# A change to a kernel

A Trainium2 kernel in raw Bass. Each change is traced through the code before it is run; then its result is given, and at the end why.

## The inputs

From the reference program:

~~~python
D_MODEL = 1024
BATCH = 1
SEQ = 1024
DEPTH = 1
CHUNK = 64
Q_BLOCK = 128
PLE_DIM = 256
D_FF = 4 * D_MODEL
EPS = 1e-6
GLA_HEADS = 4
GLA_DK = D_MODEL // 16
GLA_DV = D_MODEL // 8
GLA_GATE_RANK = 16
GLA_TAU = 16.0
GLA_WIDTH = GLA_HEADS * GLA_DV
MLA_HEADS = 8
MLA_NOPE = 64
MLA_ROPE = 32
MLA_V = 64
MLA_QK = MLA_NOPE + MLA_ROPE
MLA_Q_RANK = 256
MLA_KV_RANK = 128
MLA_WIDTH = MLA_HEADS * MLA_V
ROPE_THETA = 10000.0
D_MIX = GLA_WIDTH + MLA_WIDTH
IN_SPLITS = (GLA_HEADS * GLA_DK, GLA_HEADS * GLA_DK, GLA_WIDTH, GLA_GATE_RANK,
             GLA_WIDTH, MLA_Q_RANK, MLA_KV_RANK, MLA_ROPE)
D_IN = (GLA_HEADS * GLA_DK * 2 + GLA_WIDTH * 2 + GLA_GATE_RANK
        + MLA_Q_RANK + MLA_KV_RANK + MLA_ROPE)
CTX_LEN = 256
GRID_W = 64
N_MIXERS = 3
N_ATTN = (DEPTH + 2) // N_MIXERS
N_FNET = (DEPTH + 1) // N_MIXERS
N_RWKV = DEPTH // N_MIXERS
NORM_EPS = 1e-6
DA_HEADS = 8
DA_HEAD_DIM = D_MODEL // DA_HEADS // 2
ROPE_BASE = 10000.0
SUBLN_EPS = 1e-5
FN_GROUPS = 8
def setup_inputs(seed=0):
    out = dict(first_inputs(seed))
    for name, value in second_inputs(seed + 1).items():
        if name != "x":
            out[name + "_2"] = value
    return out
def setup_inputs(seed=0):
    import zlib
    import numpy as np
    out = dict(_drawn_inputs(seed))
    spreads = {}
    factors = {'gla_gate_b': 3.049,
     'mla_q_norm': 7.237,
     'mla_kv_norm': 3.843,
     'qk_norm_q': 6.832,
     'qk_norm_k': 6.745,
     'ple_norm': 4.795,
     'b_ple_gate': 4.874,
     'ctx_2': 8.0,
     'c_ctx_2': 7.507,
     'norm_gain_2': 8.0,
     'ada_b_2': 8.0,
     'final_gain_2': 7.722,
     'da_lam_q_2': 8.0,
     'da_lam_k_2': 8.0,
     'da_subln_gain_2': 22.15}
    for name, (base, spread) in spreads.items():
        noise = np.random.default_rng([zlib.crc32(name.encode()), seed]).standard_normal(out[name].shape)
        drawn = base * np.exp(spread * noise) if base else spread * noise
        out[name] = jnp.asarray(drawn.astype(out[name].dtype))
    for name, factor in factors.items():
        out[name] = (out[name] * factor).astype(out[name].dtype)
    return out
~~~

## The kernel

This version passes the check below. Parts that the changes do not touch are left out, as marked.

~~~python
from contextlib import ExitStack
import concourse.bass as bass
from concourse import mybir
F32 = mybir.dt.float32
F32R = mybir.dt.float32r
I32 = mybir.dt.int32
ALU = mybir.AluOpType
ACT = mybir.ActivationFunctionType
AX = mybir.AxisListType
P = 128
S = 1024
D = 1024
TT = S // P
KT = D // P
NCOL = 512
HALVES = S // NCOL
CTX = 256
CT = CTX // P
EPS = 1e-6
GH, GDK, GDV, GR = 4, 64, 128, 16
MH, MNOPE, MROPE, MV, MQK = 8, 64, 32, 64, 96
MQR, MKVR = 256, 128
DH, DD = 8, 64
D_FF = 4096
LAMBDA_INIT = 0.2
SLOTS = 4
RING = 4
class Tiles:
    def __init__(self):
        self.halves = [None, None]
    def __getitem__(self, at):
        rows, k, cols = at
        half, i = divmod(k, KT // 2)
        return self.halves[half][rows, i, cols]
class Chip:
# ... lines 36 to 40 left out
    def sb(self, name, shape, dt=F32, ctx=None, side=None):
        return (ctx or self.ctx).enter_context(self.nc.sbuf_tensor(name, shape, dt, side=side))
    def hold_x(self, name, ctx, halves=(0, 1)):
        for i in halves:
            self.Xhi.halves[i] = self.sb(f"{name}_hi{i}", [P, KT // 2, S], F32R, ctx)
            self.Xlo.halves[i] = self.sb(f"{name}_lo{i}", [P, KT // 2, S], F32R, ctx)
    def hold_latent(self, ctx):
        self.q_hi, self.q_lo, self.k_hi, self.k_lo = (
            self.sb(f"ma_{x}", [rows, 2, S], F32R, ctx) for x, rows in (("q_hi", MQK), ("q_lo", MQK + 1),
                                                                      ("k_hi", MQK + 1), ("k_lo", MQK)))
        self.qk_loaded = [self.sem(f"ma_qk_loaded{i}", ctx) for i in range(2)]
    def load_latent(self, sp, d, h):
        for place, src in ((self.q_hi[:, h % 2], d["mqk_hi"][0, h]), (self.k_hi[0:MQK, h % 2], d["mqk_hi"][1, h]),
                           (self.k_lo[:, h % 2], d["mqk_lo"][1, h]), (self.q_lo[0:MQK, h % 2], d["mqk_lo"][0, h])):
            sp.dma_start(place.bitcast(F32), src).then_inc(self.qk_loaded[h % 2], 16)
    def place_differential(self):
        keys = S + CTX
        with ExitStack() as ctx:
            sb = lambda name, shape, dt=F32: self.sb("da_" + name, shape, dt, ctx)
            sb("sums_place", [P, DH * TT, 2])
            prob, aT_lo = sb("prob", [P, 4, 2, keys]), sb("aT_lo", [P, 2, keys // P, 2 * P], F32R)
            low_score, inv, ratio = sb("low_score", [P, DH * TT, 2]), sb("inv", [P, DH * TT]), sb("ratio", [P, DH * TT])
            lam_in, lam_prod = sb("lam_in", [P, 2, 2, DD]), sb("lam_prod", [P, 2, DD])
# ... lines 64 to 88 stand in the diff
            sp.dma_start(place[:].bitcast(F32), src).then_inc(signal, 16)
    def banks(self, name, ctx, n=8):
        return [ctx.enter_context(self.nc.psum_tensor(f"{name}{i}", [P, NCOL], F32)) for i in range(n)]
    def sem(self, name, ctx):
        s = self.nc.alloc_semaphore(name)
        self.used.append(s)
        return s
    def renew_semaphores(self):
# ... lines 97 to 112 left out
    c.sums = c.sb("sums", [P, TT])
# ... lines 114 to 128 left out
class Weights:
    def __init__(self, chip, name, ctx, groups, done=None):
# ... lines 131 to 133 left out
        self.hi = c.sb(f"{name}_w_hi", [P, 2, KT, NCOL], F32R, ctx=ctx)
        self.lo = c.sb(f"{name}_w_lo", [P, 2, KT, NCOL], F32R, ctx=ctx)
# ... lines 136 to 140 left out
        self.chunks = [(g, k, ap) for g, aps in enumerate(groups) for k, ap in enumerate(aps)]
# ... lines 142 to 149 left out
        at = 0
# ... lines 151 to 154 left out
    def _loads(self, n):
        return sum(len(ap) if isinstance(ap, list) else 1 for m, (_, _, ap) in enumerate(self.chunks[:n + 1])
# ... lines 157 to 160 left out
    def split_hi(self, act, n):
# ... lines 162 to 166 left out
        self.nc.scalar.activation(self.hi[:, g % 2, k, 0:w], self.stage[:, n % SLOTS, 0:w], ACT.Copy)\
# ... lines 168 to 171 left out
    def split_lo_chunk(self, pool, n):
# ... lines 173 to 175 left out
        self.nc.gpsimd.tensor_tensor(self.lo[:, g % 2, k, 0:w], self.stage[:, n % SLOTS, 0:w],
                                     self.hi[:, g % 2, k, 0:w].bitcast(F32), ALU.subtract)\
# ... lines 178 to 181 left out
def product(nc, out, terms, cols, last_inc=None, ready=None):
    n = 0
    total = 3 * len(terms)
    for t, ((ah, al), (bh, bl)) in enumerate(terms):
# ... lines 186 to 193 left out
class GlaFirst:
# ... lines 195 to 198 left out
    def __init__(self, chip, ctx):
        c = chip
        self.c, self.nc = c, c.nc
        sb = lambda n, s, dt=F32: c.sb("gf_" + n, s, dt, ctx=ctx, side="right")
# ... lines 203 to 206 left out
        self.glowT = sb("glowT", [GR, S])
# ... lines 208 to 220 left out
        (self.loaded, self.qk_loaded, self.reset_ready, self.gl_turned, self.gl_ready, self.pre_ready, self.mag_ready,
         self.low_ready, self.ln_ready, self.b_ready, self.diff_ready, self.exp_ready, self.q_used, self.k_used,
         self.act_done, self.dve_done, self.cond_loaded, self.cond_zero, self.cond_ready) = (
            sem(x) for x in ("loaded", "qk_loaded", "reset_ready", "gl_turned", "gl_ready", "pre_ready", "mag_ready",
                             "low_ready", "ln_ready", "b_ready", "diff_ready", "exp_ready", "q_used", "k_used",
                             "act_done", "dve_done", "cond_loaded", "cond_zero", "cond_ready"))
    def difference(self, slot, block_len, ref, sign=1):
# ... lines 228 to 230 left out
        return self.nc.vector.tensor_tensor(o, bb, rr, ALU.subtract) if sign > 0 else \
            self.nc.vector.tensor_tensor(o, rr, bb, ALU.subtract)
# ... lines 233 to 247 left out
    def logarithm(self, act, bank):
# ... lines 249 to 251 left out
        self.nc.scalar.activation(self.mag[:], self.mag[:], ACT.Exp, scale=-1.0).then_inc(self.act_done, 1)
        act.wait_ge(self.act_done, 1)
        self.nc.scalar.activation(self.mag[:], self.mag[:], ACT.Ln, bias=1.0).then_inc(self.ln_ready, 1)
    def level(self, act, i):
# ... lines 256 to 261 left out
        self.nc.scalar.activation(self.expo[:, i % 2], self.diff[:, i % 2], ACT.Exp, scale=-1.0 / self.TAU)\
            .then_inc(self.exp_ready, 1)
    def both_signs(self, act):
# ... lines 265 to 269 left out
        self.nc.scalar.activation(self.expn[:], self.diff[:, 1], ACT.Exp, scale=-1.0 / self.TAU).then_inc(self.exp_ready, 1)
    def across(self, act):
        act.wait_ge(self.q_used, 3)
        act.wait_ge(self.k_used, 3)
        self.nc.scalar.activation(self.expo[:, 0], self.b[:], ACT.Exp, scale=1.0 / self.TAU).then_inc(self.exp_ready, 1)
# ... lines 275 to 278 left out
    def decayed_query(self, dve, i, need, src):
        dve.wait_ge(self.exp_ready, need)
        self.nc.vector.tensor_tensor(self.qs[:, i], self.q[:, 0], src, ALU.mult).then_inc(self.q_used, 1)
    def decayed_key(self, pool, i, need, src):
        pool.wait_ge(self.exp_ready, need)
        self.nc.gpsimd.tensor_tensor(self.ks[:, i], self.k[:, 0], src, ALU.mult).then_inc(self.k_used, 1)
    def running_sum(self, dve, bank):
# ... lines 286 to 291 left out
        nc.vector.tensor_tensor(self.low[:], self.low[:], self.mag[:], ALU.subtract).then_inc(self.dve_done, 1)
# ... lines 293 to 315 left out
def project_and_prepare(nc, chip, a, d, first):
# ... lines 317 to 345 left out
    with ExitStack() as ctx:
        sb = lambda n, s, dt=F32: c.sb("pp_" + n, s, dt, ctx=ctx)
# ... lines 348 to 350 left out
        at = TT * ZW
# ... lines 352 to 355 left out
        with ExitStack() as early:
            rows = c.sb("pp_rows", [P, 4, D], ctx=early)
# ... lines 358 to 377 left out
        v_lo = sb("v_lo", [P, MH, MV], F32R)
# ... lines 379 to 381 left out
        v_hi = sb("v_hi", [P, MH, MV], F32R)
# ... lines 383 to 392 left out
        z_loaded = [sem(f"z_loaded{i}") for i in range(SLOTS)]
# ... lines 394 to 444 left out
        def _(sp):
            def load_z(k):
# ... lines 447 to 449 left out
                sp.dma_start(stage[:, k % SLOTS, 0:GR], w_in[r, g_low:g_r]).then_inc(z_loaded[k % SLOTS], 16)
                sp.dma_start(stage[:, k % SLOTS, GR:ZW], w_in[r, c_q:c_q + ZW - GR]).then_inc(z_loaded[k % SLOTS], 16)
# ... lines 452 to 455 left out
            def load_x(t):
                if t >= 4:
                    sp.wait_ge(x_scaled, t - 3)
                sp.dma_start(rows[:, t % 4], a["x"][0, t * P:(t + 1) * P, :]).then_inc(x_loaded[t], 16)
# ... lines 460 to 474 left out
            for n, place in enumerate(u_rows):
                load_x(4 + n)
                sp.dma_start(w_f[:, n, 0:place.shape[1]], place).then_inc(u_loaded[n], 16)
# ... lines 478 to 486 left out
            def store_values(t):
                sp.wait_ge(v_lo_ready, t + 1)
                sp.dma_start(d["mv_hi"][:, t].rearrange("h p v -> p h v"), v_hi[:].bitcast(F32)).then_inc(v_out, 16)
                sp.dma_start(d["mv_lo"][:, t].rearrange("h p v -> p h v"), v_lo[:].bitcast(F32)).then_inc(v_out, 16)
# ... lines 491 to 497 left out
            for s in range(STEPS + 1):
# ... lines 499 to 513 left out
                if s == LOAD_FIRST:
# ... lines 515 to 518 left out
                    for place, at in ((first.q, 0), (first.k, 2)):
                        sp.dma_start(place, d["gqk"][at:at + 2, :, 0:NCOL].rearrange("k p s -> p k s"))\
                            .then_inc(first.qk_loaded, 16)
            sp.wait_ge(norm_gains_loaded, 64)
            sp.wait_ge(first.qk_loaded, 32)
            first.latent_stored = (q_out, 64 * TT), (v_out, 32 * TT)
        @block.gpsimd
        def _(pool):
# ... lines 527 to 586 left out
            pool.wait_ge(first.qk_loaded, 32)
# ... lines 588 to 594 left out
        def _(act):
            def split_hi(g, k):
                raw, arrived, count = staged(g, k)
                act.wait_ge(arrived, count)
# ... lines 599 to 604 left out
            def store(n):
                _, held, place = result(n)
                act.wait_ge(copied, n + 1)
                act.dma_start(place, held).then_inc(stored[n % RING], 16)
# ... lines 609 to 738 left out
        def _(dve):
# ... lines 740 to 752 left out
            def latents_low(t):
                dve.wait_ge(c_hi, 3 * t + 3)
                for j in range(3):
                    nc.vector.scalar_tensor_tensor(
                        out=cT_lo[:, t % 2, j, :], in0=c_bank[:, j * P:(j + 1) * P], scalar=gc[:, j:j + 1],
                        in1=cT_hi[:, t % 2, j, :].bitcast(F32), op0=ALU.mult, op1=ALU.subtract).then_inc(c_lo, 1)
# ... lines 759 to 780 left out
            def sums_of(t):
                b = t % 2
                dve.wait_ge(squares, 4 * t + 2)
                nc.vector.tensor_reduce(out=ssh[:, b, 0], in_=junk[:, 0:768].rearrange("p (h n) -> p h n", h=MH),
                                        op=ALU.add, axis=AX.X).then_inc(dve_step, 1)
# ... lines 786 to 814 left out
            def rope(t, q):
# ... lines 816 to 827 left out
                nc.vector.tensor_tensor(x1, rop[:, b, 0], rop[:, b, 1], ALU.subtract).then_inc(roped, 1)
                nc.vector.tensor_tensor(x2, rop[:, b, 2], rop[:, b, 3], ALU.add).then_inc(roped, 1)
            def low(t, m):
                q, g = divmod(m, 2)
                dve.wait_ge(hi_ready, 4 * t + m + 1)
                nc.vector.tensor_tensor(qk_lo[:, q, 4 * g:4 * g + 4, :],
                                        head_bank(t, m)[0:MQK].rearrange("p (h n) -> p h n", h=4),
                                        qk_hi[:, q, 4 * g:4 * g + 4, :].bitcast(F32), ALU.subtract).then_inc(lo_ready, 1)
# ... lines 836 to 839 left out
            def x_low(t, b):
                dve.wait_ge(x_hi_ready, 2 * t + b + 1)
                nc.vector.tensor_tensor(c.Xlo.halves[b][:, :, tok_of(t)],
                                        x_bank(t, b)[:].rearrange("p (j n) -> p j n", j=4),
                                        c.Xhi.halves[b][:, :, tok_of(t)].bitcast(F32), ALU.subtract).then_inc(x_lo_ready, 1)
# ... lines 845 to 865 left out
            for t in range(TT + 1):
# ... lines 867 to 883 left out
                if t == TT - 1:
                    dve.wait_ge(first.qk_loaded, 32)
# ... lines 886 to 1004 left out
def gated_linear_attention(nc, chip, a, d, first):
# ... lines 1006 to 1014 left out
    with ExitStack() as ctx:
        sb = lambda n, s, dt=F32: c.sb("gla_" + n, s, dt, ctx=ctx)
# ... lines 1017 to 1035 left out
        on = sb("on", [P, 2, CH, 2 * GDV])
# ... lines 1037 to 1047 left out
        qk_loaded = [first.qk_loaded, sem("qk_loaded1")]
# ... lines 1049 to 1053 left out
        scored, st_ready, st_used = sem("scored"), sem("st_ready"), sem("st_used")
# ... lines 1055 to 1073 left out
        def _(sp):
            def load_tokens(place, name, part, signal):
                t = parts[part]
                sp.dma_start(place[:, t], d[name][t].rearrange("t p n -> p t n")).then_inc(signal[part], 16)
# ... lines 1078 to 1084 left out
            for stored, count in first.latent_stored:
                sp.wait_ge(stored, count)
            def load_second():
                sp.dma_start(q[1][:], d["gqk"][0:2, :, second].rearrange("k p s -> p k s")).then_inc(qk_loaded[1], 16)
                sp.dma_start(k[1][:], d["gqk"][2:4, :, second].rearrange("k p s -> p k s")).then_inc(qk_loaded[1], 16)
# ... lines 1090 to 1115 left out
        def _(pool):
# ... lines 1117 to 1122 left out
            def prep(u, part):
                h, p = UNITS[u]
                kk = k[h][:, p]
                pool.wait_ge(qk_loaded[h], 32)
                if u >= 2 and part == 1:
                    pool.wait_ge(st_used, 2 * CH * (u - 1))
                for need, src, dst in ((), ((1, expo[:, 0], 0), (2, expo[:, 1], 1)), ((3, expo[:, 0], 2), (5, expn[:], 3)),
                                       ((7, expo[:, 1], 4),))[part]:
                    pool.wait_ge(exp_ready, 7 * u + need)
                    nc.gpsimd.tensor_tensor(ks[u % 2][:, dst], kk, src, ALU.mult).then_inc(k_used, 1)
# ... lines 1133 to 1143 left out
        def _(act):
# ... lines 1145 to 1187 left out
            def keys(n):
# ... lines 1189 to 1225 left out
        def _(dve):
# ... lines 1227 to 1280 left out
            def advance(n):
# ... lines 1282 to 1285 left out
                for hd in range(2):
                    rows, cols = slice(64 * hd, 64 * hd + 64), slice(GDV * hd, GDV * (hd + 1))
# ... lines 1288 to 1294 left out
                nc.vector.tensor_reduce(out=o_ss[:], in_=o_sq[:].rearrange("p (h n) -> p h n", h=2), op=ALU.add,
                                        axis=AX.X).then_inc(o_summed, 1)
# ... lines 1297 to 1324 left out
            nc.vector.tensor_reduce(out=pick[:], in_=c.ident[:].rearrange("p (j c) -> p c j", c=32)[:, 0:2, :], op=ALU.add,
                                    axis=AX.X).then_inc(pick_ready, 1)
# ... lines 1327 to 1349 left out
        def _(pe):
# ... lines 1351 to 1358 left out
            def scores(n):
                u, i = divmod(n, CH)
                par = u % 2
                tok = slice(i * P, (i + 1) * P)
# ... lines 1363 to 1370 left out
                for lv, at, n_s, ahead, n_t in BLOCKS:
                    at_s, at_t = i * P + at, i * P + at + ahead
                    for hd in range(2):
                        rows = slice(64 * hd, 64 * hd + 64)
# ... lines 1375 to 1377 left out
                        if (lv, at, n_s, ahead, n_t) == BLOCKS[-1]:
                            last.then_inc(scored, 1)
            def outputs(n):
# ... lines 1381 to 1383 left out
                tok = slice(i * P, (i + 1) * P)
# ... lines 1385 to 1396 left out
                nc.tensor.matmul(ob[:, 0:2 * GDV], qs[par][:, NQ, tok], state[:, p], start=True, stop=True,
                                 skip_group_check=True)
                for hd in range(2):
                    m = 2 * n + hd
                    pe.wait_ge(st_ready, m + 1)
                    last = nc.tensor.matmul(ob[:, GDV * hd:GDV * (hd + 1)], st[:, m % 4],
                                            vv[:, GDV * hd:GDV * (hd + 1)], start=False, stop=True,
                                            skip_group_check=True)
# ... lines 1405 to 1418 left out
            def modulate(g):
# ... lines 1420 to 1422 left out
                for half in range(2):
                    m = 2 * g + half
                    pe.wait_ge(ada_w_loaded[m % 4], 16 * (m // 4 + 1))
                    for j in range(KT // 2):
                        last = nc.tensor.matmul(banks[7][32 * j:32 * j + 32, :], cond[:, half * (KT // 2) + j, :],
                                                ada_w[:, m % 4, j], start=(half == 0), stop=(half == 1),
                                                skip_group_check=True)
# ... lines 1430 to 1451 left out
def latent_attention(nc, chip, a, d):
    c = chip
    HEADS_OUT = GH * GDV // P
    QT = S // P
# ... lines 1456 to 1475 left out
        for base, place, keys in ((W, 0, QT - r), (0, QT - r, r + 2)):
# ... lines 1477 to 1481 left out
    with ExitStack() as ctx:
        sb = lambda n, s, dt=F32: c.sb("ma_" + n, s, dt, ctx=ctx)
        sem = lambda n: c.sem("ma_" + n, ctx)
        sb("qk_place", [P, 4, 2, S])
        q_hi, q_lo, k_hi, k_lo, qk_loaded = c.q_hi, c.q_lo, c.k_hi, c.k_lo, c.qk_loaded
# ... lines 1487 to 1490 left out
        low_score, sums, inv = (sb(x, [P, U, 2]) for x in ("low_score", "sums", "inv"))
# ... lines 1492 to 1497 left out
        mask_ready, mask_copied, scored, low_score_ready, exp_ready = (
            sem(x) for x in ("mask_ready", "mask_copied", "scored", "low_score_ready", "exp_ready"))
# ... lines 1500 to 1515 left out
        def _(sp):
            for h in range(MH):
                if h >= 2:
                    sp.wait_ge(scored, 2 * PER * (h - 1))
# ... lines 1520 to 1523 left out
                for place, src in ((v[:, h % 2, :, 0], d["mv_hi"][h].rearrange("t p v -> p t v")),
                                   (v[:, h % 2, :, 1], d["mv_lo"][h].rearrange("t p v -> p t v"))):
                    sp.dma_start(place.bitcast(F32), src).then_inc(v_loaded[h % 2], 16)
                if h == 1:
                    sp.dma_start(c.H[:], a["x"][0].rearrange("(t p) n -> p t n", p=P)).then_inc(x_loaded, 16)
            for i in range(2):
                for place, at in ((c.mod_bias[:, i], 0), (mod_scale[:, i], D)):
                    sp.dma_start(place, d["mod_row"][i, at:at + D].rearrange("(k p) -> p k", p=P)).then_inc(mod_loaded, 16)
            sp.wait_ge(x_loaded, 16)
        @block.gpsimd
        def _(pool):
# ... lines 1535 to 1547 left out
            def low_out(g):
# ... lines 1549 to 1551 left out
                nc.gpsimd.tensor_tensor(place_of(c.Xlo, g), o_sum[x].rearrange("p (a n) -> p a n", n=W),
                                        place_of(c.Xhi, g).bitcast(F32), ALU.subtract).then_inc(o_lo, 1)
# ... lines 1554 to 1559 left out
        def _(pe):
            pe.wait_ge(mask_copied, 2)
            def score(u, z):
                h = u // PER
                s = h % 2
                qt, blocks, _ = parts(u)[z]
                if u == PER and z == 0:
                    pe.wait_ge(mask_copied, 4)
                if u % PER == 0 and z == 0:
                    pe.wait_ge(qk_loaded[s], 64 * (h // 2 + 1))
# ... lines 1570 to 1574 left out
                keys = blocks * P
                tile = score_tile(u, z)
                for at in range(0, keys, NCOL):
                    end = min(at + NCOL, keys)
# ... lines 1579 to 1586 left out
                last.then_inc(scored, 1)
# ... lines 1588 to 1598 left out
            def values(n):
# ... lines 1600 to 1610 left out
                for cols, j, place, skip, low, first in (todo[cut:] if half else todo[:cut]):
# ... lines 1612 to 1614 left out
                    else:
                        last = nc.tensor.matmul(o_bank[:, cols], v[:, s, j].rearrange("p a v -> p (a v)"),
                                                pT_hi[:, g % 2, place, skip:W], start=first, stop=True,
                                                skip_group_check=True)
# ... lines 1619 to 1634 left out
        def _(act):
# ... lines 1636 to 1649 left out
            def high(u, i):
                m = CHUNKS * u + i
                _, blocks, place, b = chunk(u, i)
# ... lines 1653 to 1682 left out
        def _(dve):
            def row_min(u, z):
                blocks = parts(u)[z][1]
                dve.wait_ge(scored, 2 * u + z + 1)
                nc.vector.tensor_reduce(out=low_score[:, u, z:z + 1], in_=score_tile(u, z)[:, 0:blocks * P], op=ALU.min,
                                        axis=AX.X).then_inc(low_score_ready, 1)
# ... lines 1689 to 1691 left out
            def low(u, i):
                m = CHUNKS * u + i
                _, blocks, place, b = chunk(u, i)
                where = (slice(None), u // 2 % 2, slice(place, place + blocks), slice(b * P, (b + 1) * P))
                dve.wait_ge(hi_ready, m + 1)
                nc.vector.tensor_tensor(pT_lo[where],
                                        turn_bank[m % 2][:, 0:blocks * P].rearrange("p (j q) -> p j q", q=P),
                                        pT_hi[where].bitcast(F32), ALU.subtract).then_inc(lo_ready, 1)
# ... lines 1700 to 1722 left out
def residual_to_differential(nc, chip, a, d):
# ... lines 1724 to 1767 left out
    with ExitStack() as ctx:
        sb = lambda n, s, dt=F32: c.sb("rm_" + n, s, dt, ctx=ctx)
        sem = lambda n: c.sem("rm_" + n, ctx)
        with ExitStack() as early:
            h_hi, h_lo = (c.sb(f"rm_h_{x}", [P, FT, S], F32R, ctx=early) for x in ("hi", "lo"))
# ... lines 1773 to 1777 left out
        ctx_hi, ctx_lo = (c.sb(f"ctx_{x}", [P, KT, CTX], F32R, ctx=ctx) for x in ("hi", "lo"))
# ... lines 1779 to 1820 left out
        c.z_loaded, c.v_loaded = [[dsem(f"{x}{i}") for i in range(2)] for x in ("z_loaded", "v_loaded")]
        block = ctx.enter_context(nc.Block())
        def rows(n):
# ... lines 1824 to 1877 left out
        def _(sp):
            def load(n):
                if n >= SLOTS:
                    sp.wait_ge(w_lo_ready, n - SLOTS + 1)
                sp.dma_start(stage[:, n % SLOTS], rows(n)).then_inc(loaded[n % SLOTS], 16)
# ... lines 1883 to 1911 left out
            def store(n):
                p, kind, f, at = outs[n]
                i = n % 2
                for part, t in enumerate((out_hi, out_lo)[:1 + has_low[n]]):
# ... lines 1916 to 1918 left out
                    if kind == "v":
                        held = held.rearrange("p (h n) -> p h n", h=4)
                        place = d[("dv_hi", "dv_lo")[part]][h:h + 4, :, at, :].rearrange("h p n -> p h n")
                    elif kind == "q":
                        place = d["dq"][h, part, :, columns(n)]
                    elif kind == "z":
                        place = d["dz"][h, :, columns(n)]
                    else:
                        place = d[("dk_hi", "dk_lo")[part]][h].rearrange("z p s -> (z p) s")[:, columns(n)]
                    sp.dma_start(place, held).then_inc(stored[i], 16)
# ... lines 1929 to 1956 left out
        c.dp_stored = [(stored[i], 16 * sum(1 + has_low[m] for m in range(i, N, 2))) for i in range(2)]
        @block.gpsimd
        def _(pool):
            def split_lo(n):
                hi, lo = parts(n)
# ... lines 1962 to 1968 left out
                nc.gpsimd.tensor_tensor(lo, stage[:, n % SLOTS], hi.bitcast(F32), ALU.subtract).then_inc(w_lo_ready, 1)
# ... lines 1970 to 1987 left out
            def shifted_low(t):
                for b in range(2):
                    pool.wait_ge(full_ready, 2 * t + b + 1)
                    hi, lo = ((ctx_hi, ctx_lo) if t >= TT else (c.Xhi.halves[b], c.Xlo.halves[b]))
                    ks = slice(4 * b, 4 * b + 4) if t >= TT else slice(0, 4)
                    tok = tok_of(t - TT if t >= TT else t)
                    nc.gpsimd.tensor_tensor(lo[:, ks, tok], full[b].rearrange("p (k n) -> p k n", n=P),
                                            hi[:, ks, tok].bitcast(F32), ALU.subtract).then_inc(x_lo_ready[2], 1)
# ... lines 1996 to 2018 left out
        def _(act):
            def split(n):
                act.wait_ge(loaded[n % SLOTS], 16 * (n // SLOTS + 1))
                hi, _ = parts(n)
# ... lines 2023 to 2033 left out
                nc.scalar.activation(hi, stage[:, n % SLOTS], ACT.Copy).then_inc(w_hi_ready, 1)
# ... lines 2035 to 2162 left out
        def _(dve):
# ... lines 2164 to 2167 left out
            def x_low(i, t, b):
                dve.wait_ge(x_hi_ready[i], KT * t + 4 * (b + 1))
                for j in range(4):
                    k = 4 * b + j
                    nc.vector.scalar_tensor_tensor(out=c.Xlo[:, k, tok_of(t)], in0=turn_bank[i][b][:, tok_of(j)],
                                                   scalar=c.gains[:, 1 + i, k:k + 1],
                                                   in1=c.Xhi[:, k, tok_of(t)].bitcast(F32), op0=ALU.mult,
                                                   op1=ALU.subtract).then_inc(x_lo_ready[i], 1)
# ... lines 2176 to 2190 left out
            for g in range(G):
                for o in range(UP):
# ... lines 2193 to 2198 left out
                    nc.vector.tensor_tensor(h_lo[:, f, cols_of(h)], act_r[:, n % 2], h_hi[:, f, cols_of(h)].bitcast(F32),
                                            ALU.subtract).then_inc(h_lo_ready, 1)
# ... lines 2201 to 2213 left out
            def pt_low(h):
                dve.wait_ge(pt_hi_ready, PK * (h + 1))
                for k in range(PK):
                    nc.vector.tensor_tensor(pT_lo[:, k, cols_of(h)], pt_bank[k][:], pT_hi[:, k, cols_of(h)].bitcast(F32),
                                            ALU.subtract).then_inc(pt_lo_ready, 1)
# ... lines 2219 to 2276 left out
            def low(n):
                dve.wait_ge(hi_ready, n + 1)
                stored_before(dve, n)
                lo, hi = (t[:, n % 2, 0:width(n)] for t in (out_lo, out_hi))
                if outs[n][1] == "q":
                    nc.vector.scalar_tensor_tensor(out=lo, in0=source(n), scalar=Q_SCALE, in1=hi, op0=ALU.mult,
                                                   op1=ALU.subtract).then_inc(lo_ready, 1)
                else:
                    nc.vector.tensor_tensor(lo, source(n), hi, ALU.subtract).then_inc(lo_ready, 1)
# ... lines 2286 to 2293 left out
        def _(pe):
# ... lines 2295 to 2304 left out
            def by_tile(bank, t, slot, signal, first=None):
                product(nc, bank[:], [((c.Xhi[:, k, tok_of(t)], c.Xlo[:, k, tok_of(t)]),
                                       (w_hi[:, slot, k], w_lo[:, slot, k])) for k in range(KT)], NCOL, signal,
# ... lines 2308 to 2426 left out
                    if n == KT + 2 + 4 * j:
                        turn(2, TT + j)
def differential_attention(nc, chip, a, d):
    c = chip
    K = S + CTX
    KB = K // P
    QT = S // P
    N = DH * QT
# ... lines 2435 to 2447 stand in the diff
        lam_in, lam_prod, o_sb = (c.da[x] for x in ("lam_in", "lam_prod", "o_sb"))
        lam_sum, lam_exp, lam = sb("lam_sum", [P, 2]), sb("lam_exp", [P, 2]), sb("lam", [P, 1])
        scores = [ctx.enter_context(nc.psum_tensor(f"da_scores{i}", [P, 3 * NCOL], F32)) for i in range(2)]
        bank_a, bank_b = c.banks("da_turn", ctx, 2)
        z_loaded, v_loaded = c.z_loaded, c.v_loaded
        qk_loaded = [sem(f"qk_loaded{i}") for i in range(2)]
        lam_loaded, lam_step, lam_summed, lam_exped = (
            sem("lam_loaded"), sem("lam_step"), sem("lam_summed"), sem("lam_exped"))
        scored, low_score_ready, exp_ready = sem("scored"), sem("low_score_ready"), sem("exp_ready")
# ... lines 2457 to 2467 left out
        def _(sp):
            sp.dma_start(lam_in[:, 0], a["da_lam_q_2"].to_broadcast([P, 2, DD])).then_inc(lam_loaded, 16)
            sp.dma_start(lam_in[:, 1], a["da_lam_k_2"].to_broadcast([P, 2, DD])).then_inc(lam_loaded, 16)
            for signal, count in c.dp_stored:
                sp.wait_ge(signal, count)
            c.load_head(sp, d, 1, 0, qk_loaded[1])
            c.load_head(sp, d, 1, 1, qk_loaded[1])
# ... lines 2475 to 2486 stand in the diff
        @block.tensor
        def _(pe):
            def score(n, z):
                h, qt = divmod(n, QT)
# ... lines 2491 to 2505 stand in the diff
                    pe.wait_ge(prob_ready, n + 1)
                    if n >= 3:
                        bank_a_read(pe, n)
                elif i == 2:
                    pe.wait_ge(lo_ready, CHUNKS * n + 2)
                elif n:
                    pe.wait_ge(lo_ready, CHUNKS * n)
# ... lines 2513 to 2516 left out
            def values(n):
                p, half = divmod(n - 2, 2)
                h, pair = divmod(p, QT // 2)
# ... lines 2520 to 2528 left out
                for j in HALF[half]:
                    for x, y in ((v_hi, aT_hi), (v_hi, aT_lo), (v_lo, aT_hi)):
                        last = nc.tensor.matmul(bank_a[:, 0:2 * P], x[s][:, j], y[:, p % 2, j],
                                                start=(j == HALF[half][0] and x is v_hi and y is aT_hi),
                                                stop=(j == HALF[half][-1] and x is v_lo))
                last.then_inc(o_ready, 1)
            for n in STEPS:
# ... lines 2536 to 2538 left out
                if n + 3 < N:
                    score(n + 3, 0)
                if n >= 2:
                    values(n)
                if 0 <= n < N:
                    turn(n, 2)
                if n + 3 < N:
# ... lines 2546 to 2555 stand in the diff
                    act.wait_ge(turned, CHUNKS * (n - BUF + 1))
                nc.scalar.activation(prob[:, n % BUF, z], scores[z][:, 0:K], ACT.Exp, scale=-1.0,
                                     bias=low_score[:, n, z:z + 1], accum_out=sums[:, n, z:z + 1])\
                    .then_inc(exp_ready, 1)
            def high(n, i):
                j, e = 4 * i, min(4 * i + 4, KB)
                act.wait_ge(turned, CHUNKS * n + i + 1)
# ... lines 2563 to 2565 left out
                                     turn_bank(i)[:, 0:(e - j) * P].rearrange("p (j q) -> p j q", q=P),
                                     ACT.Copy).then_inc(hi_ready, 1)
            def out(n):
                p = (n - 2) // 2
                m, i = divmod(p, 2)
                act.wait_ge(o_ready, n - 1)
                if m >= 2 and i == 0:
                    act.wait_ge(o_stored[m % 2], 16 * (m // 2))
# ... lines 2574 to 2584 stand in the diff
                    high(n, 2)
                if n + 3 < N:
                    exp(n + 3, 0)
        @block.gpsimd
        def _(pool):
            for n in range(N):
                pool.wait_ge(ratio_ready, n + 1)
                p0, p1 = prob[:, n % BUF, 0], prob[:, n % BUF, 1]
                nc.gpsimd.tensor_scalar(p1, p1, ratio[:, n:n + 1], 1.0, ALU.mult, ALU.mult).then_inc(rest_scaled, 1)
                pool.wait_ge(rest_scaled, n + 1)
# ... lines 2595 to 2609 stand in the diff
                                        axis=AX.X).then_inc(low_score_ready, 1)
            def weigh(n):
                dve.wait_ge(exp_ready, 2 * n + 2)
                nc.vector.reciprocal(inv[:, n:n + 1], sums[:, n, 1:2]).then_inc(inv_ready, 1)
                dve.wait_ge(inv_ready, n + 1)
                nc.vector.tensor_scalar(ratio[:, n:n + 1], inv[:, n:n + 1], sums[:, n, 0:1], lam[:], ALU.mult, ALU.mult)\
                    .then_inc(ratio_ready, 1)
            def low(n, i):
                j, e = 4 * i, min(4 * i + 4, KB)
                dve.wait_ge(hi_ready, CHUNKS * n + i + 1)
                q = slice((n % 2) * P, (n % 2 + 1) * P)
                nc.vector.tensor_tensor(aT_lo[:, n // 2 % 2, j:e, q],
                                        turn_bank(i)[:, 0:(e - j) * P].rearrange("p (j q) -> p j q", q=P),
                                        aT_hi[:, n // 2 % 2, j:e, q].bitcast(F32), ALU.subtract).then_inc(lo_ready, 1)
            def add(n):
                p = (n - 2) // 2
                m, i = divmod(p, 2)
                o = o_sb[:, m % 2, 2 * i * P:2 * (i + 1) * P]
                dve.wait_ge(o_ready, n - 1)
                dve.wait_ge(o_copied, p + 1)
                nc.vector.tensor_tensor(o, bank_a[:, 0:2 * P], o, ALU.add).then_inc(o_added, 1)
# ... lines 2631 to 2641 stand in the diff
                    add(n)
                if 0 <= n < N:
                    low(n, 2)
def head_norm_project(nc, chip, a, d, out):
    c = chip
    SUB_EPS = 1e-5
    QT2 = TT // HALVES
    weights = a["da_w_out_2"][0]
# ... lines 2650 to 2652 left out
    PACK = 4
    ZS = 4
    with ExitStack() as ctx:
        sb = lambda n, s, dt=F32: c.sb("hp_" + n, s, dt, ctx=ctx)
# ... lines 2657 to 2662 left out
        rows = sb("rows", [PACK, PACK, P])
# ... lines 2664 to 2676 left out
        z_loaded = [sem(f"z_loaded{i}") for i in range(ZS)]
# ... lines 2678 to 2687 left out
        def _(sp):
# ... lines 2689 to 2692 left out
            def load_z(n):
# ... lines 2694 to 2696 left out
                sp.dma_start(z[:, n % ZS], d["dz"][h, :, half * NCOL:(half + 1) * NCOL]).then_inc(z_loaded[n % ZS], 16)
# ... lines 2698 to 2736 left out
        def _(act):
# ... lines 2738 to 2748 left out
            def inverse_root(p):
# ... lines 2750 to 2754 left out
                nc.scalar.activation(rs[:, p % 2], rs[:, p % 2], ACT.Exp, scale=-0.5).then_inc(head_rstd, 1)
            act.preload_act_table_set("natural_log_exp_and_others")
# ... lines 2757 to 2780 left out
        def _(pe):
            def sums(p):
# ... lines 2783 to 2785 left out
                for i in range(PACK):
                    n = PACK * p + i
                    pe.wait_ge(squared, n + 1)
                    nc.tensor.matmul(sum_bank[p % 2][0:PACK, :], band[:, PACK - i:2 * PACK - i], sq[:, n % 2],
                                     start=(i == 0), stop=False, skip_group_check=True).then_inc(summed, 1)
                if p == 0:
                    pe.wait_ge(eps_ready, 1)
                for i in range(QT2):
                    heads = slice(PACK * pack, PACK * (pack + 1))
                    last = nc.tensor.matmul(sum_bank[p % 2][0:PACK, i * P:(i + 1) * P],
                                            eps.rearrange("p (h t) -> p t h", t=TT)[:, half * QT2 + i, heads], c.ident[:],
                                            start=False, stop=True, skip_group_check=True)
                last.then_inc(eps_added, 1)
            def wide(n):
# ... lines 2800 to 2804 left out
                nc.tensor.matmul(wide_bank[n % 2][:], rows[:, n % PACK, :], rs[:, n // PACK % 2], start=True, stop=True)\
                    .then_inc(wide_ready, 1)
            def by_head(half, h):
# ... lines 2808 to 2810 left out
                for i in range(QT2):
                    if half and h == 0:
                        pe.wait_ge(added, QT2 + i + 1)
                    tok = slice((half * QT2 + i) * P, (half * QT2 + i + 1) * P)
                    for m, (x, y) in enumerate(((c.Xhi, w.hi), (c.Xhi, w.lo), (c.Xlo, w.hi))):
                        last = nc.tensor.matmul(banks[i][:], x[:, h, tok], y[:, 0, h], start=(h == 0 and m == 0),
                                                stop=(h == DH - 1 and m == 2), skip_group_check=True)
                    if h == DH - 1:
                        last.then_inc(result_ready, 1)
            def result(half, i):
                n = half * 2 * QT2 + QT2 + i
                pe.wait_ge(added, n - QT2 + 1)
                tok = slice((half * QT2 + i) * P, (half * QT2 + i + 1) * P)
# ... lines 2824 to 2851 left out
        def _(dve):
# ... lines 2853 to 2858 left out
            nc.vector.tensor_scalar(gain[:], gain[:], 1.0 - LAMBDA_INIT, None, ALU.mult).then_inc(gain_ready, 1)
            dve.wait_ge(gain_ready, 1)
            def mix(n):
                dve.wait_ge(squared, n + 1)
                dve.wait_ge(z_loaded[n % ZS], 16 * (n // ZS + 1))
# ... lines 2864 to 2970 left out
def shape_constants():
# ... lines 2972 to 2975 left out
    axis = (f(10000.0) ** (-np.arange(0, 32, 2, dtype=f) / f(32))).astype(f)
# ... lines 2977 to 2988 left out
    for name, array in [(n, inputs[n]) for n in _INS] + list(shape_constants().items()):
        array = np.ascontiguousarray(array)
# ... lines 2991 to 2997 left out
~~~

## The check

Each version is built for the chip and then run in the instruction-level simulator with its race detector on. The run must end, and the outputs must be finite and agree with the reference within bounds. A version can fail by a data race, a semaphore race, a deadlock, NaN or inf, wrong values, a read of memory that it has not written, or a refusal by the build. The simulator fills memory that was never written with NaN and refuses most reads of bytes that still belong to an earlier tile.

## Change 1, to the kernel above

~~~diff
--- before.py
+++ after.py
@@ -64,25 +64,29 @@
             sb("space_a", [P, 256])
             aT_hi = sb("aT_hi", [P, 2, keys // P, 2 * P], F32R)
             o_sb = sb("o_sb", [P, 2, NCOL])
-            sb("space_d", [P, 3584])
+            sb("space_d", [P, 2048])
+            v_lo0 = sb("v_lo0", [P, keys // P, P], F32R)
+            sb("space_f", [P, 256])
             q0 = sb("q0", [P, 2, S], F32R)
             k_hi0, v_hi0 = sb("k_hi0", [P, 2, keys], F32R), sb("v_hi0", [P, keys // P, P], F32R)
             sb("space_b", [P, 256])
             q1, v_hi1 = sb("q1", [P, 2, S], F32R), sb("v_hi1", [P, keys // P, P], F32R)
             sb("space_c", [P, 768])
-            k_lo0, v_lo0 = sb("k_lo0", [P, 2, keys], F32R), sb("v_lo0", [P, keys // P, P], F32R)
-            sb("space_e", [P, 256])
-            k_hi1, k_lo1 = sb("k_hi1", [P, 2, keys], F32R), sb("k_lo1", [P, 2, keys], F32R)
-            v_lo1 = sb("v_lo1", [P, keys // P, P], F32R)
+            k_lo0, twin0 = sb("k_lo0", [P, 2, keys // 2], F32R), sb("twin0", [P, 2, S], F32R)
+            sb("space_e", [P, 768])
+            k_hi1, k_lo1 = sb("k_hi1", [P, 2, keys], F32R), sb("k_lo1", [P, 2, keys // 2], F32R)
+            twin1, v_lo1 = sb("twin1", [P, 2, S], F32R), sb("v_lo1", [P, keys // P, P], F32R)
         self.da = dict(prob=prob, aT_lo=aT_lo, aT_hi=aT_hi, low_score=low_score, inv=inv, ratio=ratio, lam_in=lam_in,
-                       lam_prod=lam_prod, o_sb=o_sb, q=(q0, q1), k_hi=(k_hi0, k_hi1), k_lo=(k_lo0, k_lo1),
+                       lam_prod=lam_prod, o_sb=o_sb, q=(q0, q1), twin=(twin0, twin1), k_hi=(k_hi0, k_hi1), k_lo=(k_lo0, k_lo1),
                        v_hi=(v_hi0, v_hi1), v_lo=(v_lo0, v_lo1))
     def load_head(self, sp, d, h, z, signal):
-        q, k_hi, k_lo = (self.da[x][h % 2] for x in ("q", "k_hi", "k_lo"))
+        q, twin, k_hi, k_lo = (self.da[x][h % 2] for x in ("q", "twin", "k_hi", "k_lo"))
         hi, lo = d["dk_hi"][h, z], d["dk_lo"][h, z]
         rows = slice(z * DD, (z + 1) * DD)
+        half = (S + CTX) // 2
         for place, src in ((q[0:DD, z], d["dq"][h, 0, rows]), (q[DD:P, z], d["dq"][h, 1, rows]),
-                           (k_hi[0:DD, z], hi), (k_hi[DD:P, z], hi), (k_lo[0:DD, z], lo), (k_lo[DD:P, z], lo)):
+                           (k_hi[0:DD, z], hi), (k_hi[DD:P, z], hi), (k_lo[0:DD, z], lo[:, 0:half]),
+                           (k_lo[DD:P, z], lo[:, half:2 * half]), (twin[DD:P, z], d["dq"][h, 0, rows])):
             sp.dma_start(place.bitcast(F32), src).then_inc(signal, 16)
     def load_values(self, sp, d, h, signal):
         for place, src in ((self.da["v_hi"][h % 2], d["dv_hi"][h]), (self.da["v_lo"][h % 2], d["dv_lo"][h])):
@@ -2435,13 +2439,15 @@
     CHUNKS = -(-KB // 4)
     BUF = 4
     PIECES = [(at, min(at + NCOL, K)) for at in range(0, K, NCOL)]
+    LOW_PIECES = [(0, 0, NCOL), (1, K // 2, 2 * NCOL), (1, 2 * NCOL, K), (0, NCOL, K // 2)]
+    LOADS = 7
     STEPS = range(-3, N + 2)
     HALF = (range(0, KB // 2), range(KB // 2, KB))
     with ExitStack() as ctx:
         sb = lambda n, s, dt=F32: c.sb("da_" + n, s, dt, ctx=ctx)
         sem = lambda n: c.sem("da_" + n, ctx)
-        sb("place", [P, 46720])
-        q, k_hi, k_lo, v_hi, v_lo = (c.da[x] for x in ("q", "k_hi", "k_lo", "v_hi", "v_lo"))
+        sb("place", [P, 47488])
+        q, twin, k_hi, k_lo, v_hi, v_lo = (c.da[x] for x in ("q", "twin", "k_hi", "k_lo", "v_hi", "v_lo"))
         prob, aT_hi, aT_lo = (c.da[x] for x in ("prob", "aT_hi", "aT_lo"))
         low_score, inv, ratio = (c.da[x] for x in ("low_score", "inv", "ratio"))
         sums = c.da_sums
@@ -2475,12 +2481,13 @@
             c.load_values(sp, d, 1, v_loaded[1])
             for m in range(N // 4):
                 h, half = divmod(m, 2)
+                if not half and h + 2 < DH:
+                    sp.wait_ge(scored, 2 * QT * (h + 1))
+                    c.load_head(sp, d, h + 2, 0, qk_loaded[h % 2])
+                    c.load_head(sp, d, h + 2, 1, qk_loaded[h % 2])
                 sp.wait_ge(o_added, 2 * (m + 1))
                 sp.dma_start(d["do"][h, :, half * NCOL:(half + 1) * NCOL], o_sb[:, m % 2]).then_inc(o_stored[m % 2], 16)
                 if half and h + 2 < DH:
-                    sp.wait_ge(scored, 2 * QT * (h + 1))
-                    c.load_head(sp, d, h + 2, 0, qk_loaded[h % 2])
-                    c.load_head(sp, d, h + 2, 1, qk_loaded[h % 2])
                     c.load_values(sp, d, h + 2, v_loaded[h % 2])
             for i in range(2):
                 sp.wait_ge(o_stored[i], 16 * (N // 8))
@@ -2491,15 +2498,20 @@
                 s = h % 2
                 if qt == 0:
                     if h == 0:
-                        pe.wait_ge(z_loaded[z], 16 * 6)
+                        pe.wait_ge(z_loaded[z], 16 * LOADS)
                     elif z == 0:
-                        pe.wait_ge(qk_loaded[s], 16 * 12 * ((h + 1) // 2 if s else h // 2))
+                        pe.wait_ge(qk_loaded[s], 32 * LOADS * ((h + 1) // 2 if s else h // 2))
                 if n:
                     pe.wait_ge(exp_ready, 2 * n + z - 1)
+                tok = slice(qt * P, (qt + 1) * P)
                 for at, end in PIECES:
-                    for i, k in enumerate((k_hi, k_lo)):
-                        last = nc.tensor.matmul(scores[z][:, at:end], q[s][:, z, qt * P:(qt + 1) * P],
-                                                k[s][:, z, at:end], start=(i == 0), stop=(i == 1))
+                    nc.tensor.matmul(scores[z][:, at:end], q[s][:, z, tok], k_hi[s][:, z, at:end],
+                                     start=True, stop=False, skip_group_check=True)
+                for half, at, end in LOW_PIECES:
+                    rows = slice(half * DD, (half + 1) * DD)
+                    last = nc.tensor.matmul(scores[z][:, at:end], (twin if half else q)[s][rows, z, tok],
+                                            k_lo[s][rows, z, at - half * (K // 2):end - half * (K // 2)],
+                                            start=False, stop=True, skip_group_check=True)
                 last.then_inc(scored, 1)
             def turn(n, i):
                 if i == 0:
@@ -2546,10 +2558,10 @@
                     score(n + 3, 1)
         @block.scalar
         def _(act):
-            for signal, count in c.dp_stored:
-                act.wait_ge(signal, count)
-            act.wait_ge(lam_summed, 1)
-            nc.scalar.activation(lam_exp[:], lam_sum[:], ACT.Exp).then_inc(lam_exped, 1)
+            act.preload_act_table_set("natural_log_exp_and_others")
+            def lam_exps():
+                act.wait_ge(lam_summed, 1)
+                nc.scalar.activation(lam_exp[:], lam_sum[:], ACT.Exp).then_inc(lam_exped, 1)
             def exp(n, z):
                 act.wait_ge(low_score_ready, 2 * n + z + 1)
                 if n >= BUF:
@@ -2574,11 +2586,16 @@
                 nc.scalar.activation(o_sb[:, m % 2, 2 * i * P:2 * (i + 1) * P], bank_a[:, 0:2 * P], ACT.Copy)\
                     .then_inc(o_copied, 1)
             for n in STEPS:
+                if n == 0:
+                    for signal, count in c.dp_stored:
+                        act.wait_ge(signal, count)
                 if 0 <= n < N:
                     high(n, 0)
                     high(n, 1)
                 if 0 <= n + 2 < N:
                     exp(n + 2, 1)
+                if n == -2:
+                    lam_exps()
                 if n >= 2 and n % 2 == 0:
                     out(n)
                 if 0 <= n < N:
@@ -2595,15 +2612,17 @@
                 nc.gpsimd.tensor_tensor(p0, p0, p1, ALU.add).then_inc(prob_ready, 1)
         @block.vector
         def _(dve):
-            dve.wait_ge(lam_loaded, 32)
-            nc.vector.tensor_tensor(lam_prod[:], lam_in[:, 0], lam_in[:, 1], ALU.mult).then_inc(lam_step, 1)
-            dve.wait_ge(lam_step, 1)
-            nc.vector.tensor_reduce(out=lam_sum[:], in_=lam_prod[:], op=ALU.add, axis=AX.X).then_inc(lam_summed, 1)
-            dve.wait_ge(lam_exped, 1)
-            nc.vector.tensor_tensor(lam[:], lam_exp[:, 1:2], lam_exp[:, 0:1], ALU.subtract).then_inc(lam_step, 1)
-            dve.wait_ge(lam_step, 2)
-            nc.vector.tensor_scalar(lam[:], lam[:], -LAMBDA_INIT, None, ALU.add).then_inc(lam_step, 1)
-            dve.wait_ge(lam_step, 3)
+            def lam_sums():
+                dve.wait_ge(lam_loaded, 32)
+                nc.vector.tensor_tensor(lam_prod[:], lam_in[:, 0], lam_in[:, 1], ALU.mult).then_inc(lam_step, 1)
+                dve.wait_ge(lam_step, 1)
+                nc.vector.tensor_reduce(out=lam_sum[:], in_=lam_prod[:], op=ALU.add, axis=AX.X).then_inc(lam_summed, 1)
+            def lam_minus():
+                dve.wait_ge(lam_exped, 1)
+                nc.vector.tensor_tensor(lam[:], lam_exp[:, 1:2], lam_exp[:, 0:1], ALU.subtract).then_inc(lam_step, 1)
+                dve.wait_ge(lam_step, 2)
+                nc.vector.tensor_scalar(lam[:], lam[:], -LAMBDA_INIT, None, ALU.add).then_inc(lam_step, 1)
+                dve.wait_ge(lam_step, 3)
             def row_min(n, z):
                 dve.wait_ge(scored, 2 * n + z + 1)
                 nc.vector.tensor_reduce(out=low_score[:, n, z:z + 1], in_=scores[z][:, 0:K], op=ALU.min,
@@ -2631,11 +2650,15 @@
             for n in STEPS:
                 if 0 <= n + 2 < N:
                     row_min(n + 2, 1)
+                if n == -2:
+                    lam_sums()
                 if 0 <= n < N:
                     low(n, 0)
                     low(n, 1)
                 if n + 3 < N:
                     row_min(n + 3, 0)
+                if n == -2:
+                    lam_minus()
                 if 0 <= n + 2 < N:
                     weigh(n + 2)
                 if n >= 2 and n % 2:
~~~

### Trace

1. Hunks in order.
- `place_differential`: `space_d` 3584→2048, `v_lo0` moves ahead of `q0`, new `space_f`, `twin0`, `twin1`; `k_lo` becomes [P,2,640]; `space_e` 256→768.
- `load_head`: 7 DMAs instead of 6; `k_lo` key halves on partition halves; `twin[64:128]` gets the high query.
- Constants: `LOW_PIECES`, `LOADS = 7`, `place` 46720→47488.
- SP: next head's loads move to the even `m`, ahead of the `o_added` wait.
- PE `score`: new wait counts; three full matmuls, then four 64-row matmuls into `scores[z]`.
- ACT: `dp_stored` waits move to n=0; table preload; `lam_exps` at n=-2.
- DVE: lambda work split into `lam_sums`, `lam_minus`, both at n=-2.

2. Does `place` still cover the layout? Counts are fp32 words per partition.
- Old run `space_d`..`space_c`: 3584 first. New: 2048+1280+256 = 3584, so `q0` through `space_c` keep their offsets.
- Old tail: 2560+1280+256+2560+2560+1280 = 10496. New tail: 1280+2048+768+2560+1280+2048+1280 = 11264. The growth is 768 = 47488−46720.
- `k_hi1` starts at 1280+2048+768 = 4096 into the tail, as before (2560+1280+256).
- `place` is 189952 bytes; the persistent tensors are left out, so no total can be formed. The constant agrees with the layout.

3. Semaphore counts for loads.
- Head 0: 7×16 = 112 = `16 * LOADS` on `z_loaded[z]`. The caller of head 0 is left out; `load_head` supplies the 7.
- Head 1: two calls, 224; wait 32·7·((1+1)//2) = 224. Head 2: s=0, 224·1. Head 3: 448. Head 7: 896, four loads on slot 1. Head 6: 672, three loads on slot 0.
- Can a later load fill the count? Head h+2 is issued only after `scored >= 16(h+1)`, which follows PE's wait for head h. The counts are exact.

4. The moved SP loads. At m=0, SP waits `scored >= 16`, all of head 0's scores, before overwriting `q0`, `twin0`, `k_hi0`, `k_lo0`; the increment rides the last matmul, and matmuls complete in program order.
- Does that wait need a store queued behind it? `scored` 16 comes at PE step n=4 (`score(7, 1)`). ACT's `out` waits on `o_stored[0]` first at m=2, p=4, n=10. At m=2 SP waits `scored >= 32` (step n=12); store 0 is already issued. Store 2 is needed by ACT at m=4, n=18. There is no cycle.
- `load_values` stays behind `o_added >= 2(m+1)` on odd m.

5. Values. `q` holds the high query on rows 0–63 and the low query on rows 64–127; `k_hi` is duplicated, so the full matmul gives (qhi+qlo)·khi.
- (0,0,512): `q[0:64]` × `k_lo[0:64, z, 0:512]`.
- (1,640,1024): `twin[64:128]` × `k_lo[64:128, z, 0:384]`, keys 640–1023.
- (1,1024,1280): columns 384:640, keys 1024–1279.
- (0,512,640): `k_lo[0:64, z, 512:640]`.
- All 1280 keys are covered once. Only qlo·klo is dropped, the term the three-product splits elsewhere also omit. `twin[0:64]` is never written and never read. Both operands of each matmul start on the same partition.

6. Written-bits. `scores[z]` spans three banks: 0:512, 512:1024, 1024:1280. Each `start=True` matmul clears its own bank and sets the bits on its columns; the four later ones lie inside one bank each and add. Accumulation is right.

7. Can two row tiles write one bank together? Issue order: A rows 0–63 → bank 0; B rows 64–127 → bank 1 (384 columns); C rows 64–127 → bank 2 (256 columns); D rows 0–63 → bank 1 (128 columns).
- B and D come from different row tiles and write bank 1, on all four quadrants, with no `wait_ge` between them.
- The Trainium skill, "PSUM — Partial Sum Buffer", states that different row tiles may not access one bank at once, that software must synchronise them, and that such a pair raises the collision error. Disjoint columns do not help.
- The Trainium skill, "TensorE: Matmul & The Clock Gate", states that matmuls on distinct row groups run concurrently, starting in order a few ns apart.
- By hand: A and B start together; A streams 512 columns, B 384; C follows B on its row tile; D follows A on its row tile and starts after C starts. C shares B's rows, so it streams after B's columns, and D starts no earlier than C. In streaming terms B is done feeding before D begins, with a 128-column margin from A's greater length.
- So the interposed C and the lengths separate B and D in time, but no semaphore does. B's drain against D's start is closed only by that margin and the C ordering. The full-row matmul into bank 0 and A share rows 0–63 and are separated by two further matmuls.
- The suspicion stays partly open: separation by queue order through C, not by a wait.

8. ACT's moved `dp_stored` waits. Before n=0, ACT now writes `prob`, `sums`, `lam_exp` through `exp(0,0)`, `exp(0,1)`, `exp(1,0)` and further.
- The wait evidently guards a `da` buffer that aliases the previous block's `out_hi`/`out_lo` staging. At n=0 the first writes are `high`, into `aT_hi`, and later `o_sb`; these remain behind the wait. DVE's `aT_lo` follows `hi_ready`.
- `exp(0,0)` follows `low_score_ready` ← `scored` ← `z_loaded`. Whether `prob` or `low_score` overlaps the staging depends on allocations left out. `lam_in` is loaded ahead of SP's wait.
- From `score(8, 0)` on, everything follows head 1's loads, issued behind `dp_stored`.

9. Lambda chain at n=-2. DVE: `row_min(0,1)`, `lam_sums`, `row_min(1,0)`, `lam_minus`, `weigh(0)`. ACT: `exp(0,1)`, `lam_exps`, `exp(1,0)`.
- `lam_exps` needs `lam_summed`, which needs only `lam_loaded`. `row_min(1,0)` needs `scored >= 3`; `score(1,0)` needs `exp_ready >= 1`, given at n=-3. `lam_minus` then finds `lam_exped`.
- `weigh(0)` reads `lam` after `dve.wait_ge(lam_step, 3)`. Exp is in the preloaded set. No cycle and no early read.

10. Early loads of head 0 into moved buffers. `v_lo0` now sits in former `space_d`, and `twin0` covers tail words 1280–3328, formerly `k_lo0` and `v_lo0`. `twin0` lies within bytes already loaded early; `v_lo0` is new ground. The previous block's tensors there and the point of that load are left out.

11. Weighing. Counts, layout, values and wait cycles close on printed lines. No fault is certain. The possible ones, in order: the B/D pair in bank 1 of `scores[z]`, then aliasing under `v_lo0` or `prob`, which the printed lines cannot show. The riskiest new access is D's write to `scores[z][:, 512:640]`; the order in `LOW_PIECES`, which places `(1, 2 * NCOL, K)` on B's rows between B and D, is what closes it. The forecast is a pass, with a PSUM bank race as the main alternative.

Verdict before the run: it passes the check (chance of passing: 60 in 100).

### Result

The version failed with a data race.

~~~text
PsumBankConflict: PSUM bank conflict (core 0): PE WRITE(da_scores0) and the earlier PE WRITE(da_scores0) both use PSUM bank 1, partitions 0-31, and nothing orders them: the earlier instruction is PE instruction #8975 and engine PE is only synchronized with PE instructions through #8970. PSUM collision: two Tensor Engine matmuls from different row tiles (stationary operands at SBUF partitions 64 and 0, tiling mode 64x128) write the same PSUM bank quadrant (partitions 0-127 and 0-127) without ordering. The PE array runs different row tiles of one tiling mode concurrently; on trn2 this is NRT error 1004 (PSUM_COLLISION) at 4 or more fp32 columns per matmul and silently wrong sums at 1-2 columns.
Prior Instruction I-18936 :  PE Matmult out=[dt.float32@da_scores0_set+640:[[1536, 128], [1, 384]]] in=[dt.float32r@da_k_lo0_set+81920:[[1280, 64], [1, 384]], dt.float32r@da_twin0_set+131072:[[2048, 64], [1, 128]]] start_tensor_calc=False stop_tensor_calc=True tile_size=(64, 128) tile_position=(64, 0) 
Current Instruction I-18938 :  PE Matmult out=[dt.float32@da_scores0_set+512:[[1536, 128], [1, 128]]] in=[dt.float32r@da_k_lo0_set+512:[[1280, 64], [1, 128]], dt.float32r@da_q0_set:[[2048, 64], [1, 128]]] start_tensor_calc=False stop_tensor_calc=True tile_size=(64, 128) tile_position=(0, 0)  update:S[da_scored]++1
~~~

## Trying a fix

Step 7 found this pair: the prior I-18936 is `(1, K // 2, 2 * NCOL)`, 384 columns at row 64; the current I-18938 is `(0, NCOL, K // 2)`, 128 columns at row 0. Queue order through C is insufficient; the repair needs a completion wait between them.

~~~diff
--- before.py
+++ after.py
@@ -2461,4 +2461,5 @@
             sem("lam_loaded"), sem("lam_step"), sem("lam_summed"), sem("lam_exped"))
         scored, low_score_ready, exp_ready = sem("scored"), sem("low_score_ready"), sem("exp_ready")
+        low_step = sem("low_step")
         inv_ready, ratio_ready, rest_scaled, prob_ready = (
             sem(x) for x in ("inv_ready", "ratio_ready", "rest_scaled", "prob_ready"))
@@ -2510,7 +2511,11 @@
                 for half, at, end in LOW_PIECES:
                     rows = slice(half * DD, (half + 1) * DD)
+                    if at == NCOL:
+                        pe.wait_ge(low_step, 2 * n + z + 1)
                     last = nc.tensor.matmul(scores[z][:, at:end], (twin if half else q)[s][rows, z, tok],
                                             k_lo[s][rows, z, at - half * (K // 2):end - half * (K // 2)],
                                             start=False, stop=True, skip_group_check=True)
+                    if at == K // 2:
+                        last.then_inc(low_step, 1)
                 last.then_inc(scored, 1)
             def turn(n, i):
~~~

Each `score` call raises `low_step` once, on the 384-column matmul, and its 128-column matmul waits for count 2n+z+1, so the two bank 1 writes are ordered. The next increment follows that wait, so no count is taken early and no cycle forms. Within one `score` call the other row-tile pairs use different banks. The remaining risks are one more semaphore and a hidden fault in the moved buffers, such as `v_lo0`, or the late `dp_stored` waits. A pass is likely. Chance of passing: 77 in 100.

The patched version passed the check.

The run confirms that the two writes to bank 1 were the fault and that a wait on the earlier one's completion removes it; the patched version was not run on a chip. It cures the fault: the wait orders that pair. A wait was not the only repair: a split of the keys on the bank edges would also keep two row tiles out of one bank. The wait gives up any overlap of the 128-column matmul, and of what PE queues behind it, with the end of the 384-column one. The row split, `twin` and the moved waits stay.

## Why change 1 failed

The rule that decides the case stands in the message and in the Trainium skill, "PSUM — Partial Sum Buffer": different row tiles of one tiling mode may not write one bank × quadrant without software ordering, even at disjoint columns.

Before the change, each score matmul took all 128 rows of `q` and `k`, so no two row tiles existed in the loop and queue order was enough.

A chip may be exposed too: that page measures error 1004 for such writes at four or more columns; whether this pair overlaps in time there is not run.

The trace in hindsight. Step 7 found the pair, quoted the rule and noted "no `wait_ge` between them". It then argued from streaming lengths, a "128-column margin" (512 − 384), and left the matter "partly open". Its "separation by queue order through C" is no ordering of the two writes, and step 11 went wrong on it: the order in `LOW_PIECES` "is what closes it".

The assumption was that an interposed matmul on rows 64–127 is enough to order a later one on rows 0–63 after the earlier write. Program order fixes the order of starts and of ends, not a gap between them: by the second page that step 7 names, matmuls start and end in order, yet those on distinct row groups start about 4 ns apart and overlap. A timing estimate is not synchronisation, and the check refuses an unordered pair whatever its timing. The rule that step 7 quoted and the missing wait were enough to decide the case; step 11's "No fault is certain" was false.

The counts of steps 2 to 6 hold on recount. The second suspicion, aliasing under `v_lo0` or `prob`, did not appear: the patched version keeps that placement and those waits, and passed.

To carry over. When a matmul is split into row tiles (operands on different partition ranges), map each piece's output columns to 512-column fp32 banks. Two row tiles of one tiling mode that write one bank on a common quadrant need ordering, such as a wait on the earlier write's completion or an explicit drain, or a cut on the bank edge that gives each its own bank; a matmul of one of these row tiles placed between them, or a length margin, does not order them.
